# A change to a kernel

A Trainium2 kernel in Tile for eight cores. Each change is traced through the code before it is run; then its result is given, and at the end why.

## The reference

~~~python
import math
import jax, jax.numpy as jnp
from jax import lax
import numpy as np
D_MODEL = 1024
BATCH = 1
SEQ = 1024
DEPTH = 2
N_MIXERS = 2
EXPAND = 2
D_INNER = EXPAND * D_MODEL
CONF_KERNEL = 31
HEADDIM = 64
SSD_HEADS = D_INNER // HEADDIM
SSD_GROUPS = 4
D_STATE = 128
SSD_CONV = 5
CHUNK = 128
SSD_CONV_DIM = D_INNER + 2 * SSD_GROUPS * D_STATE
SSD_IN = D_INNER + SSD_CONV_DIM + 2 * SSD_HEADS
N_CONF_LAYERS = (DEPTH + 1) // 2
N_SSD_LAYERS = DEPTH // 2
EPS = 1e-5
kernel_name = "bidir_conformer_ssd_hybrid"
def rmsnorm(x, w):
    xf = x.astype(jnp.float32)
    y = xf * lax.rsqrt(jnp.mean(xf * xf, axis=-1, keepdims=True) + EPS)
    return (y * w.astype(jnp.float32)).astype(x.dtype)
def layernorm(x, w, b):
    xf = x.astype(jnp.float32)
    mu = jnp.mean(xf, axis=-1, keepdims=True)
    xc = xf - mu
    var = jnp.mean(xc * xc, axis=-1, keepdims=True)
    y = xc * lax.rsqrt(var + EPS)
    return (y * w.astype(jnp.float32) + b.astype(jnp.float32)).astype(x.dtype)
def dwconv_centred(x, w, b):
    width, ch = w.shape
    pad = (width - 1) // 2
    y = lax.conv_general_dilated(
        x, w[:, None, :].astype(x.dtype), window_strides=(1,), padding=[(pad, pad)],
        dimension_numbers=("NWC", "WIO", "NWC"), feature_group_count=ch)
    return y + b.astype(x.dtype)
def conformer_mixer(h, w_in, dw_w, dw_b, ln_w, ln_b, w_out):
    proj = h @ w_in
    v, g, z = jnp.split(proj, 3, axis=-1)
    u = v * jax.nn.sigmoid(g)
    u = dwconv_centred(u, dw_w, dw_b)
    u = layernorm(u, ln_w, ln_b)
    u = jax.nn.silu(u) * jax.nn.silu(z)
    return u @ w_out
def ssd_chunked(x, dt, A, B, C):
    in_dtype = x.dtype
    f32 = jnp.float32
    x, dt, A, B, C = (t.astype(f32) for t in (x, dt, A, B, C))
    b, s, H, P = x.shape
    G, N = B.shape[2], B.shape[3]
    hpg = H // G
    nc = s // CHUNK
    xdt = (x * dt[..., None]).reshape(b, nc, CHUNK, G, hpg, P)
    a = (dt * A).reshape(b, nc, CHUNK, G, hpg)
    a = jnp.transpose(a, (0, 3, 4, 1, 2))
    Bc = B.reshape(b, nc, CHUNK, G, N)
    Cc = C.reshape(b, nc, CHUNK, G, N)
    acs = jnp.cumsum(a, axis=-1)
    diff = acs[..., :, None] - acs[..., None, :]
    mask = jnp.tril(jnp.ones((CHUNK, CHUNK), dtype=bool))
    Lmat = jnp.where(mask, jnp.exp(jnp.where(mask, diff, 0.0)), 0.0)
    CB = jnp.einsum("bclgn,bcsgn->bgcls", Cc, Bc)
    M = CB[:, :, None] * Lmat
    y_diag = jnp.einsum("bghcls,bcsghp->bclghp", M, xdt)
    decay_states = jnp.exp(acs[..., -1:] - acs)
    states = jnp.einsum("bclgn,bghcl,bclghp->bcghpn", Bc, decay_states, xdt)
    chunk_decay = jnp.exp(acs[..., -1])
    def step(hstate, inp):
        dec, st = inp
        return hstate * dec[..., None, None] + st, hstate
    h0 = jnp.zeros((b, G, hpg, P, N), f32)
    _, state_in = lax.scan(step, h0, (jnp.moveaxis(chunk_decay, 3, 0), jnp.moveaxis(states, 1, 0)))
    state_in = jnp.moveaxis(state_in, 0, 1)
    y_off = jnp.einsum("bclgn,bcghpn,bghcl->bclghp", Cc, state_in, jnp.exp(acs))
    y = (y_diag + y_off).reshape(b, s, H, P)
    return y.astype(in_dtype)
def ssd_mixer(h, w_in, conv_w, conv_b, dt_bias, A_log, D_skip, norm_w, w_out):
    b, s, _ = h.shape
    proj = h @ w_in
    z = proj[..., :D_INNER]
    xBC = proj[..., D_INNER:D_INNER + SSD_CONV_DIM]
    dt_raw = proj[..., D_INNER + SSD_CONV_DIM:]
    xBC = jax.nn.silu(dwconv_centred(xBC, conv_w, conv_b))
    xs = xBC[..., :D_INNER].reshape(b, s, SSD_HEADS, HEADDIM)
    Bm = xBC[..., D_INNER:D_INNER + SSD_GROUPS * D_STATE].reshape(b, s, SSD_GROUPS, D_STATE)
    Cm = xBC[..., D_INNER + SSD_GROUPS * D_STATE:].reshape(b, s, SSD_GROUPS, D_STATE)
    dt = jax.nn.softplus(dt_raw.reshape(b, s, 2, SSD_HEADS).astype(jnp.float32)
                         + dt_bias.astype(jnp.float32))
    A = -jnp.exp(A_log.astype(jnp.float32))
    y_fwd = ssd_chunked(xs, dt[:, :, 0], A[0], Bm, Cm)
    flip = lambda t: jnp.flip(t, axis=1)
    y_bwd = flip(ssd_chunked(flip(xs), flip(dt[:, :, 1]), A[1], flip(Bm), flip(Cm)))
    y = y_fwd + y_bwd + xs * D_skip[:, None].astype(xs.dtype)
    y = y.reshape(b, s, D_INNER)
    y = rmsnorm(y * jax.nn.silu(z), norm_w)
    return y @ w_out
def setup_float32(seed: int = 0) -> dict:
    key = jax.random.key(0)
    ks = jax.random.split(key, 20)
    f32 = jnp.float32
    NC, NS = N_CONF_LAYERS, N_SSD_LAYERS
    x = jax.random.normal(ks[0], (BATCH, SEQ, D_MODEL), f32)
    norm_w = 1.0 + 0.02 * jax.random.normal(ks[1], (DEPTH, D_MODEL), f32)
    final_norm_w = 1.0 + 0.02 * jax.random.normal(ks[2], (D_MODEL,), f32)
    cm_w_in = jax.random.normal(ks[3], (NC, D_MODEL, 3 * D_INNER), f32) * D_MODEL ** -0.5
    cm_dw_w = jax.random.normal(ks[4], (NC, CONF_KERNEL, D_INNER), f32) * CONF_KERNEL ** -0.5
    cm_dw_b = 0.02 * jax.random.normal(ks[5], (NC, D_INNER), f32)
    cm_ln_w = 1.0 + 0.02 * jax.random.normal(ks[6], (NC, D_INNER), f32)
    cm_ln_b = 0.02 * jax.random.normal(ks[7], (NC, D_INNER), f32)
    cm_w_out = jax.random.normal(ks[8], (NC, D_INNER, D_MODEL), f32) * D_INNER ** -0.5
    ssd_w_in = jax.random.normal(ks[9], (NS, D_MODEL, SSD_IN), f32) * D_MODEL ** -0.5
    ssd_conv_w = jax.random.normal(ks[10], (NS, SSD_CONV, SSD_CONV_DIM), f32) * SSD_CONV ** -0.5
    ssd_conv_b = 0.02 * jax.random.normal(ks[11], (NS, SSD_CONV_DIM), f32)
    u = jax.random.uniform(ks[12], (NS, 2, SSD_HEADS), f32)
    dt0 = jnp.exp(u * (math.log(0.1) - math.log(0.001)) + math.log(0.001))
    ssd_dt_bias = dt0 + jnp.log(-jnp.expm1(-dt0))
    ssd_A_log = jnp.log(jax.random.uniform(ks[13], (NS, 2, SSD_HEADS), f32, 1.0, 16.0))
    ssd_D = 1.0 + 0.1 * jax.random.normal(ks[14], (NS, SSD_HEADS), f32)
    ssd_norm_w = 1.0 + 0.02 * jax.random.normal(ks[15], (NS, D_INNER), f32)
    ssd_w_out = jax.random.normal(ks[16], (NS, D_INNER, D_MODEL), f32) * D_INNER ** -0.5
    return {"x": x, "norm_w": norm_w, "final_norm_w": final_norm_w,
            "cm_w_in": cm_w_in, "cm_dw_w": cm_dw_w, "cm_dw_b": cm_dw_b,
            "cm_ln_w": cm_ln_w, "cm_ln_b": cm_ln_b, "cm_w_out": cm_w_out,
            "ssd_w_in": ssd_w_in, "ssd_conv_w": ssd_conv_w, "ssd_conv_b": ssd_conv_b,
            "ssd_dt_bias": ssd_dt_bias, "ssd_A_log": ssd_A_log, "ssd_D": ssd_D,
            "ssd_norm_w": ssd_norm_w, "ssd_w_out": ssd_w_out}
def reference_float32(x, norm_w, final_norm_w, cm_w_in, cm_dw_w, cm_dw_b, cm_ln_w, cm_ln_b, cm_w_out,
              ssd_w_in, ssd_conv_w, ssd_conv_b, ssd_dt_bias, ssd_A_log, ssd_D, ssd_norm_w, ssd_w_out):
    h = x
    for i in range(DEPTH):
        hn = rmsnorm(h, norm_w[i])
        j = i // N_MIXERS
        if i % N_MIXERS == 0:
            out = conformer_mixer(hn, cm_w_in[j], cm_dw_w[j], cm_dw_b[j], cm_ln_w[j], cm_ln_b[j], cm_w_out[j])
        else:
            out = ssd_mixer(hn, ssd_w_in[j], ssd_conv_w[j], ssd_conv_b[j], ssd_dt_bias[j], ssd_A_log[j],
                            ssd_D[j], ssd_norm_w[j], ssd_w_out[j])
        h = h + out
    return rmsnorm(h, final_norm_w)
_drawn_inputs = setup_float32
def setup_float32(seed=0):
    import zlib
    import numpy as np
    out = dict(_drawn_inputs(seed))
    spreads = {}
    factors = {'final_norm_w': 2.783,
     'cm_dw_b': 3.303,
     'cm_ln_w': 5.369,
     'cm_ln_b': 6.457,
     'ssd_conv_b': 2.683,
     'ssd_norm_w': 3.952}
    for name, (base, spread) in spreads.items():
        noise = np.random.default_rng([zlib.crc32(name.encode()), seed]).standard_normal(out[name].shape)
        drawn = base * np.exp(spread * noise) if base else spread * noise
        out[name] = __import__('jax').numpy.asarray(drawn.astype(out[name].dtype))
    for name, factor in factors.items():
        out[name] = (out[name] * factor).astype(out[name].dtype)
    return out
def setup_inputs():
    return {k: jnp.asarray(v).astype(jnp.bfloat16) for k, v in setup_float32(0).items()}
def reference(**inputs):
    out = reference_float32(**{k: v.astype(jnp.float32) for k, v in inputs.items()})
    return jax.tree.map(lambda v: v.astype(jnp.bfloat16), out)
~~~

## The kernel

This version passes the check below. Parts that the changes do not touch are left out, as marked.

~~~python
from contextlib import ExitStack
import concourse.bass as bass
from concourse import mybir
from concourse.replica_groups import PhysicalAddress, get_dma_mask_from_physical, logical_to_physical_core_id
BF = mybir.dt.bfloat16
F32 = mybir.dt.float32
ACT = mybir.ActivationFunctionType
ALU = mybir.AluOpType
ENG = mybir.EngineType
G = [list(range(8))]
EPS = 1e-5
def input_shard_spec():
    return {}
def kernel(tc, ins, outs):
    nc = tc.nc
    x = ins["x"][0]
    out = outs[0][0]
    sdma = nc.sync.dma_start
    gdma = nc.gpsimd.dma_start
    with (
        tc.sbuf_pool(name="const", bufs=1) as cp,
        tc.sbuf_pool(name="big", bufs=1) as bp,
        tc.sbuf_pool(name="work", bufs=2) as wp,
        tc.psum_pool(name="psum", bufs=1) as pp,
        tc.tile_pool(name="dram", bufs=1, space=bass.MemoryType.DRAM) as dp,
        ExitStack() as order,
    ):
        def k4(name, shape):
            return bp.tile(shape, BF, name=name, tag="k4", bufs=7)
        def k2(name, shape):
            return bp.tile(shape, BF, name=name, tag="k2", bufs=10)
        def k8(name, shape):
            return bp.tile(shape, BF, name=name, tag="k8", bufs=4)
        def ps_mm(name="mm"):
            return pp.tile([128, 512], F32, name=name, tag="mm", bufs=4)
        def ps_acc(name="acc"):
            return pp.tile([128, 512], F32, name=name, tag="acc", bufs=2)
        def ps_tp(name="tp"):
            return pp.tile([128, 1024], BF, name=name, tag="tp", bufs=2)
# ... lines 40 to 54 left out
        dww = cp.tile([32, 256], BF, name="dww")
        nc.vector.memset(dww[:], 0.0)
        sdma(out=dww[0:31, :], in_=ins["cm_dw_w"][0][:, bass.ds(pid * 256, 256)])
        vec = cp.tile([38, 128], BF, name="vec")
# ... lines 59 to 69 left out
        rowb = cp.tile([128, 5, 4], BF, name="rowb")
# ... lines 71 to 73 left out
        warm = cp.tile([128, 512], BF, name="warm")
        nc.vector.memset(warm[:], 0.5)
        def keep_warm(n):
            ps = pp.tile([128, 512], F32, name="wps", tag="tp", bufs=2)
            for _ in range(n):
                nc.tensor.matmul(ps[:], lhsT=warm[:, 0:128], rhs=warm[:], start=True, stop=True)
        keep_warm(15)
        onesf = cp.tile([128, 128], F32, name="onesf")
        nc.gpsimd.memset(onesf[:], 1.0)
        identf = cp.tile([128, 128], F32, name="identf")
        nc.gpsimd.affine_select(out=identf[:], in_=onesf[:], compare_op=ALU.is_equal, fill=0.0, base=0,
                                pattern=[[-1, 128]], channel_multiplier=1)
        ident = cp.tile([128, 128], BF, name="ident")
        nc.vector.tensor_copy(out=ident[:], in_=identf[:])
        mhalf = cp.tile([128, 8], F32, name="mhalf")
        nc.gpsimd.memset(mhalf[:], -0.5)
        vecn = cp.tile([16, 128], BF, name="vecn")
        gdma(out=vecn[:], in_=ins["norm_w"].rearrange("l (k p) -> (l k) p", p=128))
        onemean = cp.tile([128, 1], BF, name="onemean")
        nc.vector.memset(onemean[:], 1.0 / 2048)
        onesb = cp.tile([128, 128], BF, name="onesb")
        nc.vector.memset(onesb[:], 1.0)
        hid = cp.tile([128, 32], BF, name="hid")
        nc.vector.tensor_tensor(out=hid[:], in0=ident[:, 0:32], in1=ident[:, 32:64], op=ALU.add)
        nc.vector.tensor_tensor(out=hid[:], in0=hid[:], in1=ident[:, 64:96], op=ALU.add)
        nc.vector.tensor_tensor(out=hid[:], in0=hid[:], in1=ident[:, 96:128], op=ALU.add)
        nc.vector.tensor_scalar(out=hid[:], in0=hid[:], scalar1=0.5, scalar2=None, op0=ALU.mult)
        ss = cp.tile([128, 8], F32, name="ss")
        rs = cp.tile([128, 8], F32, name="rs")
        dgx = k2("dgx", [128, 8, 128])
        hnT = [k8(f"hnT{h}", [128, 8, 512]) for h in range(2)]
        def sq_x(i):
            nc.scalar.activation(out=junk[:], in_=xt[i][:, 0, :], func=ACT.Square, accum_out=ss[:, 2 * i:2 * i + 1])
            nc.vector.scalar_tensor_tensor(out=h1[:], in0=xt[i][:, 1, :], scalar=1.0, in1=xt[i][:, 1, :], op0=ALU.mult, op1=ALU.mult,
                                           accum_out=ss[:, 2 * i + 1:2 * i + 2])
        def fin_x(i):
            sl = slice(2 * i, 2 * i + 2)
            nc.vector.tensor_scalar(out=rs[:, sl], in0=ss[:, sl], scalar1=1.0 / 1024, scalar2=EPS, op0=ALU.mult, op1=ALU.add)
            nc.gpsimd.tensor_tensor(out=rs[:, sl], in0=rs[:, sl], in1=mhalf[:, 0:2], op=ALU.pow)
        def dg_x(i):
            for t in (2 * i, 2 * i + 1):
                nc.vector.tensor_scalar(out=dgx[:, t, :], in0=ident[:], scalar1=rs[:, t:t + 1], scalar2=None, op0=ALU.mult)
        junk = wp.tile([128, 1024], BF, name="junk", tag="junk", bufs=1)
        h1 = bp.tile([128, 1024], F32, name="h1")
        def xpose(half):
            for k in range(8):
                ps = ps_mm("tx")
                for t in range(4):
                    i = 4 * half + t
                    nc.tensor.matmul(ps[:, t * 128:(t + 1) * 128], lhsT=xt[i // 2][:, i % 2, k * 128:(k + 1) * 128],
                                     rhs=dgx[:, i, :], start=True, stop=True)
                if k % 2 == 0:
                    nc.vector.tensor_scalar(out=hnT[half][:, k, :], in0=ps[:], scalar1=vn[:, k:k + 1], scalar2=None, op0=ALU.mult)
                else:
                    nc.scalar.activation(out=hnT[half][:, k, :], in_=ps[:], func=ACT.Copy, scale=vn[:, k:k + 1])
        def proj(w, cb, half):
            ps = ps_mm()
            for k in range(8):
                nc.tensor.matmul(ps[:], lhsT=w[:, k, cb * 128:(cb + 1) * 128], rhs=hnT[half][:, k, :], start=(k == 0), stop=(k == 7))
            return ps
        upad = []
        for cb in range(2):
            u = k2(f"upad{cb}", [128, 1056])
            nc.vector.memset(u[:, 0:15], 0.0)
            nc.vector.memset(u[:, 1039:1056], 0.0)
            upad.append(u)
        def glu(cb, half, between=None):
            pv = proj(wv[0], cb, half)
            if between:
                between()
            pg = proj(wv[1], cb, half)
            th = wp.tile([128, 512], BF, name="th", tag="th")
            nc.scalar.activation(out=th[:], in_=pg[:], func=ACT.Tanh, scale=0.5)
            nc.vector.scalar_tensor_tensor(out=upad[cb][:, 15 + half * 512:15 + half * 512 + 512], in0=th[:], scalar=1.0,
                                           in1=pv[:], op0=ALU.add, op1=ALU.mult)
# ... lines 149 to 156 left out
        vn = cp.tile([128, 16], F32, name="vn")
# ... lines 158 to 165 left out
        trile = cp.tile([128, 128], F32, name="trile")
        nc.gpsimd.affine_select(out=trile[:], in_=onesf[:], compare_op=ALU.is_ge, fill=0.0, base=0,
                                pattern=[[1, 128]], channel_multiplier=-1)
        trige = cp.tile([128, 128], F32, name="trige")
        nc.gpsimd.affine_select(out=trige[:], in_=onesf[:], compare_op=ALU.is_ge, fill=0.0, base=0,
                                pattern=[[-1, 128]], channel_multiplier=1)
        mask2 = cp.tile([128, 2, 128], BF, name="mask2")
        nc.gpsimd.tensor_copy(out=mask2[:, 0, :], in_=trile[:])
        nc.gpsimd.tensor_copy(out=mask2[:, 1, :], in_=trige[:])
        lsel = cp.tile([128, 2, 128], BF, name="lsel")
        nc.gpsimd.tensor_scalar(out=lsel[:], in0=mask2[:], scalar1=-1.0, scalar2=1.0, op0=ALU.mult, op1=ALU.add)
        glu(0, 0)
        glu(1, 0, between=lambda: xpose(1))
        vps = ps_tp("vps")
        nc.tensor.transpose(vps[:, 0:38], vec[:], ident[0:38, 0:38])
        vc = cp.tile([128, 38], F32, name="vc")
# ... lines 182 to 186 left out
        dwT = cp.tile([128, 2, 32], BF, name="dwT")
        nc.vector.tensor_copy(out=dwT[:], in_=dps[:, 0:64].rearrange("p (a b) -> p a b", a=2))
        dwst = cp.tile([128, 2, 4, 8], BF, name="dwst")
        for cb in range(2):
            for q in range(4):
                for cg in range(4):
                    nc.gpsimd.tensor_copy(out=dwst[32 * q:32 * q + 32, cb, cg, :], in_=dwT[32 * cg:32 * cg + 32, cb, 8 * q:8 * q + 8])
        wd = bp.tile([128, 2, 32, 32], BF, name="wd", tag="k5", bufs=1)
        for cb in range(2):
            nc.gpsimd.tensor_tensor(
                out=wd[:, cb],
                in0=dwst[:, cb].rearrange("p g i -> p (g i)").unsqueeze(2).broadcast_to([128, 32, 32]),
                in1=hid[:].unsqueeze(1).broadcast_to([128, 32, 32]), op=ALU.mult)
        wo1 = bp.tile([128, 16, 1024], BF, name="wo1", tag="k32", bufs=1)
        wo1src = ins["cm_w_out"][0].rearrange("(k p) n -> p k n", p=128)
        usts = [k8(f"ust{cb}", [128, 4, 1032]) for cb in range(2)]
        uds = [[dp.tile([128, w], BF, name=f"ud{cb}{i}") for i, w in enumerate((527, 529))] for cb in range(2)]
        def bounce(cb, part):
            sdma(out=uds[cb][part][:], in_=upad[cb][:, 527 * part:527 + 529 * part])
        def spread(cb, part):
            for q in range(4):
                e = 527 - 8 * q
                dst, src = (usts[cb][32 * q:32 * q + 32, :, 0:e], uds[cb][0][:, 8 * q:527]) if part == 0 else (
                    usts[cb][32 * q:32 * q + 32, :, e:1032], uds[cb][1][:, 0:1032 - e])
                sdma(out=dst, in_=src.rearrange("(g c) t -> c g t", c=32))
        def wo1_load(c):
            sdma(out=wo1[:, 4 * c:4 * c + 4, :], in_=wo1src[:, 4 * c:4 * c + 4, :])
        xown = bp.tile([128, 1024], BF, name="xown")
        sdma(out=xown[:], in_=x[bass.ds(pid * 128, 128), :])
        win2 = ins["ssd_w_in"][0].rearrange("(k p) n -> p k n", p=128)
        wbc = bp.tile([128, 8, 128], BF, name="wbc")
        wx = bp.tile([128, 8, 256], BF, name="wx")
        wzd = bp.tile([128, 8, 264], BF, name="wzd")
# ... lines 220 to 242 left out
        rowf = cp.tile([128, 20], F32, name="rowf")
        nc.vector.tensor_copy(out=rowf[:], in_=rowb[:].rearrange("p a b -> p (a b)"))
        arow = cp.tile([128, 8], F32, name="arow")
        nc.scalar.activation(out=arow[:], in_=rowf[:, 8:16], func=ACT.Exp)
        nc.vector.tensor_scalar(out=arow[:], in0=arow[:], scalar1=-1.0, scalar2=None, op0=ALU.mult)
        zs = [k2(f"zs{cb}", [128, 8, 128]) for cb in range(2)]
        us = [k2(f"us{cb}", [128, 8, 128]) for cb in range(2)]
        zr = [k2(f"zr{cb}", [128, 8, 128]) for cb in range(2)]
        ur = [k2(f"ur{cb}", [128, 8, 128]) for cb in range(2)]
        dgw = k4("dgw", [128, 16, 128])
        for i in range(16):
            nc.vector.tensor_scalar(out=dgw[:, i, :], in0=ident[:], scalar1=vc[:, i:i + 1], scalar2=None, op0=ALU.mult)
        def zproj(cb, half):
            pz = proj(wv[2], cb, half)
            nc.scalar.activation(out=zs[cb][:, half * 4:half * 4 + 4, :], in_=pz[:].rearrange("p (s t) -> p s t", s=4), func=ACT.Silu)
        def conv31(cb):
            for half in range(2):
                ps = ps_acc("cv")
                for i in range(8):
                    for cg in range(4):
                        nc.tensor.matmul(ps[32 * cg:32 * cg + 32, :], lhsT=wd[:, cb, cg * 8 + i, :],
                                         rhs=usts[cb][:, cg, half * 512 + i:half * 512 + i + 512],
                                         start=(i == 0), stop=(i == 7), tile_position=(0, 32 * cg))
                nc.scalar.activation(out=us[cb][:, half * 4:half * 4 + 4, :], in_=ps[:].rearrange("p (s t) -> p s t", s=4),
                                     func=ACT.Identity, bias=vc[:, 18 + cb:19 + cb])
# ... lines 268 to 271 left out
        conv31(1)
        usq = [k2(f"usq{cb}", [128, 8, 128]) for cb in range(2)]
        stl = cp.tile([128, 8, 4], F32, name="stl")
        str_ = cp.tile([128, 8, 4], F32, name="str_")
        epsr = cp.tile([128, 8, 4], F32, name="epsr")
        nc.vector.memset(epsr[:], 0.0)
        nc.vector.memset(epsr[:].rearrange("p s (c k) -> p (s c) k", k=2)[:, :, 1:2], EPS / 16)
        mrc = cp.tile([128, 128], BF, name="mrc")
# ... lines 280 to 282 left out
        for cb in range(2):
            for half in range(2):
                sl = slice(4 * half, 4 * half + 4)
                nc.vector.tensor_tensor(out=usq[cb][:, sl, :], in0=us[cb][:, sl, :], in1=us[cb][:, sl, :], op=ALU.mult)
        for cb in range(2):
            for j in range(8):
                for kind, src in enumerate((us, usq)):
                    o = 4 * j + 2 * cb + kind
                    nc.tensor.matmul(mps[:, o:o + 1], lhsT=src[cb][:, j, :], rhs=onemean[:], start=True, stop=True)
        nc.vector.tensor_tensor(out=stl[:], in0=mps[:, 0:32].rearrange("p (s t) -> p s t", t=4), in1=epsr[:], op=ALU.add)
        zproj(1, 1)
        keep_warm(2)
        with tc.collective(replica_groups=G, shared_outs=[t[:] for t in zr + ur] + [str_[:]], sems=5) as cc:
            parts = [(zr[0], zs[0]), (ur[0], us[0]), (ur[1], us[1]), (str_, stl), (zr[1], zs[1])]
            def send(i):
                r, m = parts[i]
                return cc.remote_dma_broadcast_einops(r[:], m[:], remote_sem=cc.sems[i], rearrange="R p S t -> S p R t")
            incs = [send(i) for i in range(4)]
            cc.wait_inc(cc.sems[3], incs[3], acquire=[str_[:]])
            lst = cp.tile([128, 4], F32, name="lst")
            nc.vector.reduce_sum(out=lst[:, 0:2], in_=str_[:].rearrange("p r (c k) -> p k (r c)", k=2), axis=mybir.AxisListType.X)
            nc.vector.scalar_tensor_tensor(out=lst[:, 2:3], in0=lst[:, 0:1], scalar=lst[:, 0:1], in1=lst[:, 1:2], op0=ALU.mult, op1=ALU.subtract)
            nc.vector.tensor_scalar(out=lst[:, 2:3], in0=lst[:, 2:3], scalar1=-1.0, scalar2=EPS, op0=ALU.mult, op1=ALU.max)
            nc.gpsimd.tensor_tensor(out=lst[:, 3:4], in0=lst[:, 2:3], in1=mhalf[:, 0:1], op=ALU.pow)
            incs.append(send(4))
            for i in (0, 1, 2, 4):
                cc.wait_inc(cc.sems[i], incs[i], acquire=[parts[i][0][:]])
        dgl = cp.tile([128, 128], BF, name="dgl")
        nc.vector.tensor_scalar(out=dgl[:], in0=ident[:], scalar1=lst[:, 3:4], scalar2=None, op0=ALU.mult)
        nc.vector.scalar_tensor_tensor(out=mrc[:, 0:1], in0=lst[:, 0:1], scalar=-1.0, in1=lst[:, 3:4], op0=ALU.mult, op1=ALU.mult)
        sb2 = ps_mm("sb2")
        nc.tensor.matmul(sb2[:, 0:128], lhsT=onesb[:], rhs=dgl[:], start=True, stop=True)
        rstd = cp.tile([128, 128], BF, name="rstd")
# ... lines 316 to 318 left out
        mrow = cp.tile([128, 128], BF, name="mrow")
# ... lines 320 to 323 left out
        dg = bp.tile([128, 3, 5, 128], BF, name="dg", tag="k5", bufs=1)
        for b in (2, 0, 1):
            for t in range(5):
                col = 21 + 5 * b + t
                nc.gpsimd.tensor_scalar(out=dg[:, b, t, :], in0=ident[:], scalar1=vc[:, col:col + 1], scalar2=None, op0=ALU.mult)
        yts = {}
        def ln_y(cb, q):
            yt = yts[cb, q] = wp.tile([128, 4, 128], BF, name="yt", tag="yt", bufs=4)
            nc.vector.tensor_tensor(out=yt[:], in0=ur[cb][:, 4 * q:4 * q + 4, :], in1=rstd[:].unsqueeze(1).broadcast_to([128, 4, 128]), op=ALU.mult)
        def ln_mm(cb, q):
            sl = slice(4 * q, 4 * q + 4)
            ps = ps_mm("ln")
            for j in range(4):
                s = 2 * (4 * q + j) + cb
                reg = ps[:, j * 128:(j + 1) * 128]
                nc.tensor.matmul(reg, lhsT=dgw[:, s, :], rhs=yts[cb, q][:, j, :], start=True, stop=False)
                nc.tensor.matmul(reg, lhsT=lnr[:, s * 128:(s + 1) * 128], rhs=mrow[:], start=False, stop=True)
            sg = wp.tile([128, 4, 128], BF, name="sg", tag="sg")
            nc.scalar.activation(out=sg[:], in_=ps[:].rearrange("p (a b) -> p a b", a=4), func=ACT.Silu)
            nc.vector.tensor_tensor(out=gT[:, cb, sl, :], in0=sg[:], in1=zr[cb][:, sl, :], op=ALU.mult)
        cq = [(cb, q) for cb in range(2) for q in range(2)]
        for a in cq:
# ... lines 346 to 349 left out
        def wo_mm(n, i):
            cb, r = i // 8, i % 8
            nc.tensor.matmul(po[n][:, 0:256], lhsT=gT[:, cb, r, :], rhs=wo1[:, 2 * r + cb, n * 256:(n + 1) * 256], start=(i == 0), stop=(i == 15))
        h1b = k2("h1b", [128, 1024])
        hs = [k2(f"hs{n}", [128, 2, 2, 128]) for n in range(2)]
        sq = cp.tile([128, 4], F32, name="sq")
        def h1_out(n):
            ns = slice(n * 256, (n + 1) * 256)
            nc.vector.tensor_tensor(out=h1b[:, ns], in0=po[n][:, 0:256], in1=xown[:, ns], op=ALU.add)
            nc.vector.tensor_tensor(out=h1[:, ns], in0=po[n][:, 0:256], in1=xown[:, ns], op=ALU.add)
            nc.scalar.activation(out=junk[:, 0:256], in_=h1[:, ns], func=ACT.Square, accum_out=sq[:, n:n + 1])
        def h1_t(n):
            tp = ps_tp("tph")
            for k in range(2):
                nc.tensor.transpose(tp[:, k * 128:(k + 1) * 128], h1b[:, (2 * n + k) * 128:(2 * n + k + 1) * 128], ident[:])
            nc.vector.tensor_tensor(out=hs[n // 2][:, n % 2], in0=tp[:, 0:256].rearrange("p (k t) -> p k t", k=2),
                                    in1=vn[:, 8 + 2 * n:10 + 2 * n].unsqueeze(2).broadcast_to([128, 2, 128]), op=ALU.mult)
# ... lines 367 to 375 left out
        def hrk(k):
            return hr[k // 4][:, (k % 4) // 2, :, k % 2, :]
        rsall = cp.tile([128, 8, 1], F32, name="rsall")
        rs1 = cp.tile([128, 1], F32, name="rs1")
        jb = [(half, ps_acc("pb")) for half in range(2)]
        def pj(job, n):
            half, ps = job
            for k in (2 * n, 2 * n + 1):
                nc.tensor.matmul(ps[:], lhsT=wbc[:, k, :], rhs=hrk(k)[:, half * 4:half * 4 + 4, :], start=(k == 0), stop=(k == 7))
        with tc.collective(replica_groups=G, shared_outs=[hr[0][:], hr[1][:], rsall[:]], sems=5) as cc:
            def send(n):
                return cc.remote_dma_broadcast_einops(hr[n // 2][:, n % 2], hs[n // 2][:, n % 2], remote_sem=cc.sems[n], repeat="R p k t -> S p R k t")
            incs = [send(n) for n in range(3)]
            cc.wait_inc(cc.sems[0], incs[0], acquire=[hr[0][:, 0]])
            for job in jb:
                pj(job, 0)
            h1_t(3)
            incs.append(send(3))
            rsm = cp.tile([128, 1], F32, name="rsm")
            nc.vector.reduce_sum(out=rsm[:], in_=sq[:], axis=mybir.AxisListType.X)
            nc.vector.tensor_scalar(out=rsm[:], in0=rsm[:], scalar1=1.0 / 1024, scalar2=EPS, op0=ALU.mult, op1=ALU.add)
            nc.gpsimd.tensor_tensor(out=rs1[:], in0=rsm[:], in1=mhalf[:, 0:1], op=ALU.pow)
            n2 = cc.remote_dma_broadcast_einops(rsall[:], rs1[:], remote_sem=cc.sems[4], repeat="R p f -> S p R f")
            for n in range(1, 4):
                cc.wait_inc(cc.sems[n], incs[n], acquire=[hr[n // 2][:, n % 2]])
            cc.wait_inc(cc.sems[4], n2, acquire=[rsall[:]])
        wo2 = bp.tile([128, 16, 1024], BF, name="wo2")
        nc.vector.tensor_copy(out=wo2[:, :, 0:1], in_=rsall[:, 0:1, :].broadcast_to([128, 16, 1]))
        wo2src = ins["ssd_w_out"][0].rearrange("(k p) n -> p k n", p=128)
        fnw = bp.tile([128, 1024], BF, name="fnw")
        DI = bp.tile([128, 4, 128], BF, name="DI")
        for h in range(4):
            nc.vector.tensor_scalar(out=DI[:, h, :], in0=ident[:], scalar1=rowf[:, 16 + h:17 + h], scalar2=None, op0=ALU.mult)
        zg = k4("zg", [128, 8, 256])
        rawx = k4("rawx", [128, 2, 1028])
        rawb = k2("rawb", [128, 1028])
        for b in range(2):
            nc.vector.memset(rawx[:, b, 0:2], 0.0)
# ... lines 414 to 416 left out
        dtr = cp.tile([128, 2, 8, 4], F32, name="dtr")
        def zmm(c, ps, n):
            for k in (2 * n, 2 * n + 1):
                nc.tensor.matmul(ps[:, 0:264], lhsT=hrk(k)[:, c, :], rhs=wzd[:, k, :], start=(k == 0), stop=(k == 7))
        def zout(c, ps):
            nc.vector.scalar_tensor_tensor(out=dtr[:, :, c, :], in0=ps[:, 256:264].rearrange("p (d j) -> p d j", d=2),
                                           scalar=rsall[:, c, :], in1=rowf[:, 0:8].rearrange("p (d j) -> p d j", d=2), op0=ALU.mult, op1=ALU.add)
            nc.scalar.activation(out=zg[:, c, :], in_=ps[:, 0:256], func=ACT.Silu, scale=rsall[:, c, :])
        Rd = [k8(f"Rd{d}", [128, 8, 512]) for d in range(2)]
        drs = [wp.tile([128, 128], BF, name="dr", tag="dr", bufs=8) for t in range(8)]
        for t in range(8):
            nc.vector.tensor_scalar(out=drs[t][:], in0=ident[:], scalar1=rsall[:, t, :], scalar2=None, op0=ALU.mult)
        pz = [ps_mm("pz") for c in range(4)]
        for n in range(3):
# ... lines 431 to 433 left out
            for c in range(4):
                zmm(c, pz[c], n)
        rsb = k2("rsb", [128, 1024])
        def rsrow(half):
            pr = pp.tile([128, 512], F32, name="pr", tag="tp", bufs=2)
            for t in range(4):
                nc.tensor.matmul(pr[:, t * 128:(t + 1) * 128], lhsT=onesb[:], rhs=drs[4 * half + t][:], start=True, stop=True)
            nc.scalar.activation(out=rsb[:, half * 512:(half + 1) * 512], in_=pr[:], func=ACT.Copy)
# ... lines 442 to 452 left out
        dtv = cp.tile([128, 64], F32, name="dtv")
        av = cp.tile([128, 64], F32, name="av")
        def v4(t):
            return t[:].rearrange("p (d c j) -> p d c j", d=2, c=8)
# ... lines 457 to 459 left out
        av16 = cp.tile([128, 64], BF, name="av16")
        nc.vector.tensor_copy(out=av16[:], in_=av[:])
        corder = (3, 4, 2, 5, 1, 6, 0, 7)
        def rgen(c, d, eng):
            o = 32 * d + 4 * c
            eng.tensor_tensor(out=Rd[d][:, c, :].rearrange("p (h l) -> p h l", h=4), in0=mask2[:, d, :].unsqueeze(1).broadcast_to([128, 4, 128]),
                              in1=av16[:, o:o + 4].unsqueeze(2).broadcast_to([128, 4, 128]), op=ALU.mult)
# ... lines 467 to 473 left out
        def xproj(b, half):
            ps = ps_mm("px")
            for k in range(8):
                nc.tensor.matmul(ps[:], lhsT=wx[:, k, b * 128:(b + 1) * 128], rhs=hrk(k)[:, half * 4:half * 4 + 4, :],
                                 start=(k == 0), stop=(k == 7))
            nc.vector.tensor_tensor(out=rawx[:, b, 2 + half * 512:514 + half * 512], in0=ps[:], in1=rsb[:, half * 512:(half + 1) * 512], op=ALU.mult)
        xproj(0, 0)
        pf = ps_mm("pf")
        for d in range(2):
            nc.tensor.matmul(pf[:, 32 * d:32 * d + 32], lhsT=(trile if d == 0 else trige)[:], rhs=av[:, 32 * d:32 * d + 32], start=True, stop=True)
        pt = ps_mm("pt")
        nc.tensor.matmul(pt[:, 0:64], lhsT=onesf[:], rhs=av[:], start=True, stop=True)
        Fc = cp.tile([128, 64], F32, name="Fc")
        nc.vector.tensor_copy(out=Fc[:], in_=pf[:, 0:64])
        wst = cp.tile([128, 64], F32, name="wst")
# ... lines 489 to 491 left out
        dec = cp.tile([128, 64], F32, name="dec")
        nc.scalar.activation(out=dec[:], in_=pt[:, 0:64], func=ACT.Exp)
        expF = cp.tile([128, 64], F32, name="expF")
        nc.scalar.activation(out=expF[:], in_=Fc[:], func=ACT.Exp)
        Es, Xd = {}, {}
        def expo(c):
            pD = ps_mm("pD")
            for d in range(2):
                nc.tensor.matmul(pD[:], lhsT=lsel[:, d, :], rhs=Rd[d][:, c, :], start=(d == 0), stop=(d == 1))
            E = Es[c] = wp.tile([128, 512], BF, name="E", tag="E", bufs=5)
            nc.scalar.activation(out=E[:], in_=pD[:], func=ACT.Exp)
        for c in corder[:4]:
            rgen(c, 0, nc.vector)
            rgen(c, 1, nc.gpsimd)
        bown = k2("bown", [128, 1024])
        for half in range(2):
            ps = ps_acc("cv5")
# ... lines 509 to 514 left out
        late = bp.tile([128, 12, 1024], BF, name="late", tag="k32", bufs=1)
        bcT = k4("bcT", [128, 2, 1024])
        Hin = late[:, 8:12, :].rearrange("p a (b d e) -> p (a b) d e", b=2, d=2)
        Mall = late[:, 0:8, :].rearrange("p c (d h t) -> p c d h t", d=2, h=4)
        for d in range(2):
            nc.gpsimd.memset(Hin[:, 0 if d == 0 else 7, d, :], 0.0)
        with tc.collective(replica_groups=G, shared_outs=[bcT[:]], sems=1, alternate_barrier_sems=True) as cc:
            for arm in tc.SwitchCoreId([ENG.Pool], n=128):
                for to in (arm.logical ^ 1, int(arm.logical)):
                    phys = logical_to_physical_core_id(to, arm.node_id_4)
                    pa = PhysicalAddress.from_phys(phys, node_id=arm.node_id_4)
                    cc.remote_dma(bcT[:, arm.logical % 2, :], bown[:], remote_sem=cc.sems[0], pid=pa.pnc, routing_id=pa.rid,
                                  dma_engine_mask=get_dma_mask_from_physical(arm.pa.phys, phys))
            cc.wait_inc(cc.sems[0], 32, acquire=[bcT[:]])
        for c in corder[4:]:
            rgen(c, 0, nc.vector)
            rgen(c, 1, nc.gpsimd)
        xch = k4("xch", [128, 2, 1024])
        def convx(b, half):
            ps = ps_acc("cv5x")
            for t in range(5):
                nc.tensor.matmul(ps[:], lhsT=dg[:, b, t, :], rhs=rawx[:, b, half * 512 + t:half * 512 + t + 512], start=(t == 0), stop=(t == 4))
            nc.scalar.activation(out=xch[:, b, half * 512:(half + 1) * 512], in_=ps[:], func=ACT.Silu, bias=vc[:, 36 + b:37 + b])
# ... lines 538 to 540 left out
        xtm = k4("xtm", [128, 8, 256])
        btm = k2("btm", [128, 8, 128])
        cbs = k4("cbs", [128, 8, 2, 128])
        xw = [k4(f"xw{d}", [128, 8, 4, 64]) for d in range(2)]
        def cbmm(half):
            pcb = pp.tile([128, 512], F32, name="pcb", tag="tp", bufs=2)
            for i in range(4):
                cs = slice((4 * half + i) * 128, (4 * half + i + 1) * 128)
                nc.tensor.matmul(pcb[:, i * 128:(i + 1) * 128], lhsT=bcT[:, 0, cs], rhs=bcT[:, 1, cs], start=True, stop=True)
            nc.vector.tensor_tensor(out=cbs[:, 4 * half:4 * half + 4], in0=pcb[:].rearrange("p (a t) -> p a t", a=4).unsqueeze(2).broadcast_to([128, 4, 2, 128]),
                                    in1=mask2[:].unsqueeze(1).broadcast_to([128, 4, 2, 128]), op=ALU.mult)
        def mmul(c):
            nc.vector.tensor_tensor(out=Mall[:, c], in0=Es[c][:].rearrange("p (h t) -> p h t", h=4).unsqueeze(1).broadcast_to([128, 2, 4, 128]),
                                    in1=cbs[:, c].unsqueeze(2).broadcast_to([128, 2, 4, 128]), op=ALU.mult)
        def xdtm(c):
            xd = Xd[c] = wp.tile([128, 2, 4, 64], BF, name="xd", tag="xd", bufs=4)
            nc.gpsimd.tensor_tensor(out=xd[:], in0=xtm[:, c, :].rearrange("p (h e) -> p h e", h=4).unsqueeze(1).broadcast_to([128, 2, 4, 64]),
                                    in1=v4(dtv)[:, :, c, :].unsqueeze(3).broadcast_to([128, 2, 4, 64]), op=ALU.mult)
        def xtr(half):
            tpx = pp.tile([128, 1024], BF, name="tpx", tag="mm", bufs=4)
            for i in range(4):
                c = 4 * half + i
                for b in range(2):
                    o = i * 256 + b * 128
                    nc.tensor.transpose(tpx[:, o:o + 128], xch[:, b, c * 128:(c + 1) * 128], ident[:])
            nc.vector.tensor_copy(out=xtm[:, 4 * half:4 * half + 4, :], in_=tpx[:].rearrange("p (c f) -> p c f", c=4))
        def xw_fwd(lo, hi):
            nc.vector.tensor_tensor(out=xw[0][:, lo:hi].rearrange("p c h e -> p (c h) e"), in0=xtm[:, lo:hi, :].rearrange("p c (h e) -> p (c h) e", h=4),
                                    in1=wst[:, 4 * lo:4 * hi].unsqueeze(2).broadcast_to([128, 4 * (hi - lo), 64]), op=ALU.mult)
        def xw_bwd_hi(lo, hi):
            nc.vector.tensor_tensor(out=xw[1][:, lo:hi].rearrange("p c h e -> p (c h) e"), in0=xtm[:, lo:hi, :].rearrange("p c (h e) -> p (c h) e", h=4),
                                    in1=wst[:, 32 + 4 * lo:32 + 4 * hi].unsqueeze(2).broadcast_to([128, 4 * (hi - lo), 64]), op=ALU.mult)
        def xw_bwd(c):
            o = 32 + 4 * c
            nc.gpsimd.tensor_tensor(out=xw[1][:, c], in0=xtm[:, c, :].rearrange("p (h e) -> p h e", h=4),
                                    in1=wst[:, o:o + 4].unsqueeze(2).broadcast_to([128, 4, 64]), op=ALU.mult)
        sbw = [bp.tile([128, 256], BF, name=f"sbw{i}", tag="sbw", bufs=3) for i in range(7)]
        Sps = {}
        def smm(step, d, ps):
            c = step if d == 0 else 7 - step
            nc.tensor.matmul(ps[:, 0:256], lhsT=btm[:, c, :], rhs=xw[d][:, c].rearrange("p h e -> p (h e)"), start=True, stop=True)
        def state(step):
            Sps[step] = ps_mm("sS") if step < 4 else pp.tile([128, 512], F32, name="sS", tag="tp", bufs=2)
            smm(step, 0, Sps[step])
        def state_b(step):
            ps = pp.tile([128, 512], F32, name="sT", tag="tp", bufs=2)
            smm(step, 1, ps)
            dst = Hin[:, 6, 1, :] if step == 0 else sbw[step][:]
            nc.scalar.activation(out=dst, in_=ps[:, 0:256], func=ACT.Copy)
        Dh = {}
        def chain(step, d):
            eng = nc.vector if d == 0 else nc.gpsimd
            c = step if d == 0 else 7 - step
            cn = c + 1 if d == 0 else c - 1
            o = 32 * d + 4 * c
            if step == 0:
                if d == 0:
                    nc.vector.tensor_copy(out=Hin[:, 1, 0, :], in_=Sps[0][:, 0:256])
                return
            dh = wp.tile([128, 256], BF, name=f"dh{d}", tag=f"dh{d}", bufs=1)
            Dh[step, d] = dh
            eng.tensor_tensor(out=dh[:].rearrange("p (h e) -> p h e", h=4), in0=Hin[:, c, d, :].rearrange("p (h e) -> p h e", h=4),
                              in1=dec[:, o:o + 4].unsqueeze(2).broadcast_to([128, 4, 64]), op=ALU.mult)
            if d == 1:
                chain2(step, d)
        def chain2(step, d):
            eng = nc.vector if d == 0 else nc.gpsimd
            cn = step + 1 if d == 0 else 6 - step
            eng.tensor_tensor(out=Hin[:, cn, d, :], in0=Dh[step, d][:], in1=Sps[step][:, 0:256] if d == 0 else sbw[step][:], op=ALU.add)
        ysd = k4("ysd", [128, 8, 2, 128])
        ysum = cp.tile([128, 8], F32, name="ysum")
        Ops, Y2, YG = {}, {}, {}
        SEQ = """X5 B1 T2 T3 f2 i4 S0 S1 S2 S3 H0 h1 B2 g7 k1 h2 B3 X3 E1 k2 h3 W3
               O3 E6 Y3 k3 M1 X2 T4 S4 B4 h4
               O4 D3 E0 W2 Y4 k4 M6 Z3 T5 S5 B5 h5
               O2 D4 F3 E7 W1 Y2 k5 Z4 X1 T6 S6 B6 h6
               O5 D2 F4 X6 Y5 k6 M0 Z2
               O1 D5 F2 X0 Y1 M7 Z5
               O6 D1 F5 X7 Y6 Z1
               O0 D6 F1 Y0 Z6
               O7 D0 F6 Y7 Z0
               D7 F0 Z7 F7"""
        def outp(c):
            cs = slice(c * 128, (c + 1) * 128)
            pyo = ps_mm("pyo")
            nc.tensor.matmul(pyo[:], lhsT=bcT[:, 1, cs], rhs=Hin[:, c].rearrange("p d e -> p (d e)"), start=True, stop=True)
            pyd = ps_acc("pyd")
            Ops[c] = (pyo, pyd)
        def yoff(c):
            yo = Y2[c] = wp.tile([128, 2, 4, 64], BF, name="yo", tag="yo")
            nc.vector.tensor_tensor(out=yo[:], in0=Ops[c][0][:].rearrange("p (d h e) -> p d h e", d=2, h=4),
                                    in1=v4(expF)[:, :, c, :].unsqueeze(3).broadcast_to([128, 2, 4, 64]), op=ALU.mult)
        def ydiag(c):
            pyd = Ops[c][1]
            for h in range(4):
                hs_ = slice(h * 64, (h + 1) * 64)
                nc.tensor.matmul(pyd[:, hs_], lhsT=DI[:, h, :], rhs=xtm[:, c, hs_], start=True, stop=False)
                for d in range(2):
                    nc.tensor.matmul(pyd[:, hs_], lhsT=Mall[:, c, d, h, :], rhs=Xd[c][:, d, h, :], start=False, stop=False)
                for d in range(2):
                    nc.tensor.matmul(pyd[:, hs_], lhsT=ident[:], rhs=Y2[c][:, d, h, :], start=False, stop=(d == 1))
        def yfin(c):
            yg = YG[c] = wp.tile([128, 256], BF, name="yg", tag="yg", bufs=4)
            nc.vector.tensor_tensor(out=yg[:], in0=Ops[c][1][:, 0:256], in1=zg[:, c, :], op=ALU.mult)
        def ytr(c):
            yg = YG[c]
            jk = wp.tile([128, 256], BF, name="jk", tag="jk", bufs=1)
            nc.scalar.activation(out=jk[:], in_=yg[:], func=ACT.Square, accum_out=ysum[:, c:c + 1])
            pyt = ps_tp("pyt")
            for b in range(2):
                nc.tensor.transpose(pyt[:, b * 128:(b + 1) * 128], yg[:, b * 128:(b + 1) * 128], ident[:])
            for b in range(2):
                nc.scalar.activation(out=ysd[:, c, b, :], in_=pyt[:, b * 128:(b + 1) * 128], func=ACT.Copy, scale=snw[:, b:b + 1])
        order.close()
        order.enter_context(tc.manual_schedule(engines=man | {ENG.DVE}))
        tpb = ps_tp("tpb")
        for c in range(8):
            nc.tensor.transpose(tpb[:, c * 128:(c + 1) * 128], bcT[:, 0, c * 128:(c + 1) * 128], ident[:])
        nc.vector.tensor_copy(out=btm[:], in_=tpb[:].rearrange("p (c t) -> p c t", c=8))
        cbmm(0)
        cbmm(1)
        convx(0, 1)
        convx(1, 1)
        convx(0, 0)
        for c in corder[:4]:
            mmul(c)
        xtr(1)
        xw_bwd_hi(6, 8)
        xdtm(4)
        xw_bwd_hi(4, 6)
        convx(1, 0)
        state_b(0)
        state_b(1)
        xtr(0)
        ops = {"S": state, "T": state_b, "E": expo, "X": xdtm, "M": mmul, "O": outp, "Y": yoff, "D": ydiag, "Z": yfin, "F": ytr, "W": xw_bwd,
               "H": lambda i: chain(i, 0), "B": lambda i: chain(i, 1), "f": lambda i: xw_fwd(0, i), "i": lambda i: xw_fwd(2, i), "h": lambda i: chain(i, 0), "k": lambda i: chain2(i, 0), "g": lambda i: xw_fwd(4, i)}
        for op in SEQ.split():
            ops[op[0]](int(op[1]))
        yr = k4("yr", [128, 8, 2, 128])
        ysr = cp.tile([128, 8], F32, name="ysr")
        with tc.collective(replica_groups=G, shared_outs=[yr[:], ysr[:]], sems=2) as cc:
            n0 = cc.remote_dma_broadcast_einops(yr[:], ysd[:], remote_sem=cc.sems[0], rearrange="R p S c t -> S p R c t")
            n1 = cc.remote_dma_broadcast_einops(ysr[:].unsqueeze(2), ysum[:].unsqueeze(2), remote_sem=cc.sems[1], rearrange="R p S t -> S p R t")
            cc.wait_inc(cc.sems[0], n0, acquire=[yr[:]])
            cc.wait_inc(cc.sems[1], n1, acquire=[ysr[:]])
        keep_warm(14)
        yrf = yr[:].rearrange("p r c t -> p (r c) t")
        pieces = [(0, 512), (512, 768), (768, 1024)]
        po = [ps_acc("pq0"), ps_acc("pq1"), ps_mm("pq2")]
        for n, (lo, hi) in enumerate(pieces):
            for s in range(16):
                nc.tensor.matmul(po[n][:, 0:hi - lo], lhsT=yrf[:, s, :], rhs=wo2[:, s, lo:hi], start=(s == 0), stop=(s == 15))
        t2 = cp.tile([128, 4], F32, name="t2")
        nc.vector.reduce_sum(out=t2[:, 0:1], in_=ysr[:], axis=mybir.AxisListType.X)
        nc.vector.tensor_scalar(out=t2[:, 0:1], in0=t2[:, 0:1], scalar1=1.0 / 2048, scalar2=EPS, op0=ALU.mult, op1=ALU.add)
        nc.gpsimd.tensor_tensor(out=t2[:, 1:2], in0=t2[:, 0:1], in1=mhalf[:, 0:1], op=ALU.pow)
        sq3 = cp.tile([128, 4], F32, name="sq3")
        ob = k2("ob", [128, 1024])
        gat = late[:, 0:7, :]
        gst = cp.tile([128, 7, 1], F32, name="gst")
        nc.vector.memset(gst[:], 1.0)
        rso = cp.tile([128, 1], F32, name="rso")
        die, far = slice(0, 3), slice(3, 7)
        def rows_out(n):
            lo, hi = pieces[n]
            nc.vector.scalar_tensor_tensor(out=h1[:, lo:hi], in0=po[n][:, 0:hi - lo], scalar=t2[:, 1:2], in1=h1[:, lo:hi], op0=ALU.mult, op1=ALU.add)
            nc.scalar.activation(out=junk[:, 0:hi - lo], in_=h1[:, lo:hi], func=ACT.Square, accum_out=sq3[:, n:n + 1])
            nc.vector.tensor_tensor(out=ob[:, lo:hi], in0=h1[:, lo:hi], in1=fnw[:, lo:hi], op=ALU.mult)
        def rstd_out():
            nc.vector.tensor_scalar(out=rso[:], in0=sq3[:, 2:3], scalar1=1.0 / 1024, scalar2=sq3[:, 3:4], op0=ALU.mult, op1=ALU.add)
            nc.gpsimd.tensor_tensor(out=rso[:], in0=rso[:], in1=mhalf[:, 0:1], op=ALU.pow)
        def store(r):
            src = ob[:] if r == 0 else gat[:, r - 1, :]
            if r == 0:
                nc.vector.tensor_scalar(out=obs[:], in0=src, scalar1=rso[:], scalar2=None, op0=ALU.mult)
                src = obs[:]
            else:
                nc.vector.tensor_scalar(out=src, in0=src, scalar1=gst[:, r - 1, :], scalar2=None, op0=ALU.mult)
            sdma(out=out[r * 128:(r + 1) * 128, :], in_=src)
        obs = k2("obs", [128, 1024])
        rows_out(0)
        with tc.collective(replica_groups=G, shared_outs=[gat, gst[:]], sems=6) as cc:
            for step in range(4):
                for arm in tc.SwitchCoreId([ENG.Pool], n=128):
                    me = arm.logical % 8
                    peers = [logical_to_physical_core_id(arm.logical - me + r, arm.node_id_4) for r in range(8)]
                    masks = [get_dma_mask_from_physical(p, peers[0]) for p in peers]
                    bits = [sum(masks[r].bit_count() for r in g) for g in (range(1, 4), range(4, 8))]
                    to = PhysicalAddress.from_phys(peers[0], node_id=arm.node_id_4)
                    g = int(me > 3)
                    def put(dst, src, k):
                        cc.remote_dma(dst, src, remote_sem=cc.sems[2 * k + g], pid=to.pnc, routing_id=to.rid, dma_engine_mask=masks[me])
                    if me == 0:
                        if step == 0:
                            cc.wait_entry_barrier(synchronizes=[gat, gst[:]])
                        elif step > 1:
                            sl = (die, far)[step - 2]
                            for k in (0, 2):
                                cc.wait_inc(cc.sems[2 * k + step - 2], bits[step - 2], acquire=[gat[:, sl, (k // 2) * 512:(k // 2) * 512 + 512]])
                            cc.wait_inc(cc.sems[step], bits[step - 2], acquire=[gst[:, sl]])
                    elif step == 0:
                        put(gat[:, me - 1, 0:512], ob[:, 0:512], 0)
                    elif step == 1:
                        put(gat[:, me - 1, 512:1024], ob[:, 512:1024], 2)
                    elif step == 2:
                        put(gst[:, me - 1, :], rso[:], 1)
                if step == 0:
                    rows_out(1)
                    nc.vector.tensor_tensor(out=sq3[:, 3:4], in0=sq3[:, 0:1], in1=sq3[:, 1:2], op=ALU.add)
                    nc.vector.tensor_scalar(out=sq3[:, 3:4], in0=sq3[:, 3:4], scalar1=1.0 / 1024, scalar2=EPS, op0=ALU.mult, op1=ALU.add)
                    rows_out(2)
                elif step == 1:
                    rstd_out()
                    store(0)
                elif step == 2:
                    for r in range(1, 4):
                        store(r)
                else:
                    for r in range(4, 8):
                        store(r)
~~~

## The check

Each version is built for the chip and then run in the instruction-level simulator with its race detector on. The run must end, and the outputs must be finite and agree with the reference within bounds. A version can fail by a data race, a semaphore race, a deadlock, NaN or inf, wrong values, a read of memory that it has not written, or a refusal by the build. The simulator fills memory that was never written with NaN and refuses most reads of bytes that still belong to an earlier tile. Tile gives a tile its slot at its first write; tiles of one tag take their slots in the order in which the code first writes them, while other ready work may be reordered; a deadlock over slots is found when the kernel is built.

## Change 1, to the kernel above

~~~diff
--- before.py
+++ after.py
@@ -695,10 +695,8 @@
         nc.vector.tensor_scalar(out=t2[:, 0:1], in0=t2[:, 0:1], scalar1=1.0 / 2048, scalar2=EPS, op0=ALU.mult, op1=ALU.add)
         nc.gpsimd.tensor_tensor(out=t2[:, 1:2], in0=t2[:, 0:1], in1=mhalf[:, 0:1], op=ALU.pow)
         sq3 = cp.tile([128, 4], F32, name="sq3")
-        ob = k2("ob", [128, 1024])
-        gat = late[:, 0:7, :]
-        gst = cp.tile([128, 7, 1], F32, name="gst")
-        nc.vector.memset(gst[:], 1.0)
+        ob = k2("ob", [128, 1026])
+        gat = late[:].rearrange("p a f -> p (a f)")[:, 0:7 * 1026].rearrange("p (r f) -> p r f", f=1026)
         rso = cp.tile([128, 1], F32, name="rso")
         die, far = slice(0, 3), slice(3, 7)
         def rows_out(n):
@@ -708,19 +706,20 @@
             nc.vector.tensor_tensor(out=ob[:, lo:hi], in0=h1[:, lo:hi], in1=fnw[:, lo:hi], op=ALU.mult)
         def rstd_out():
             nc.vector.tensor_scalar(out=rso[:], in0=sq3[:, 2:3], scalar1=1.0 / 1024, scalar2=sq3[:, 3:4], op0=ALU.mult, op1=ALU.add)
-            nc.gpsimd.tensor_tensor(out=rso[:], in0=rso[:], in1=mhalf[:, 0:1], op=ALU.pow)
+            nc.gpsimd.tensor_tensor(out=ob[:, 1024:1026].bitcast(F32), in0=rso[:], in1=mhalf[:, 0:1], op=ALU.pow)
         def store(r):
-            src = ob[:] if r == 0 else gat[:, r - 1, :]
+            full = ob[:] if r == 0 else gat[:, r - 1, :]
+            src, sc = full[:, 0:1024], full[:, 1024:1026].bitcast(F32)
             if r == 0:
-                nc.vector.tensor_scalar(out=obs[:], in0=src, scalar1=rso[:], scalar2=None, op0=ALU.mult)
+                nc.vector.tensor_scalar(out=obs[:], in0=src, scalar1=sc, scalar2=None, op0=ALU.mult)
                 src = obs[:]
             else:
-                nc.vector.tensor_scalar(out=src, in0=src, scalar1=gst[:, r - 1, :], scalar2=None, op0=ALU.mult)
+                nc.vector.tensor_scalar(out=src, in0=src, scalar1=sc, scalar2=None, op0=ALU.mult)
             sdma(out=out[r * 128:(r + 1) * 128, :], in_=src)
         obs = k2("obs", [128, 1024])
         rows_out(0)
-        with tc.collective(replica_groups=G, shared_outs=[gat, gst[:]], sems=6) as cc:
-            for step in range(4):
+        with tc.collective(replica_groups=G, shared_outs=[gat], sems=4) as cc:
+            for step in range(3):
                 for arm in tc.SwitchCoreId([ENG.Pool], n=128):
                     me = arm.logical % 8
                     peers = [logical_to_physical_core_id(arm.logical - me + r, arm.node_id_4) for r in range(8)]
@@ -732,27 +731,23 @@
                         cc.remote_dma(dst, src, remote_sem=cc.sems[2 * k + g], pid=to.pnc, routing_id=to.rid, dma_engine_mask=masks[me])
                     if me == 0:
                         if step == 0:
-                            cc.wait_entry_barrier(synchronizes=[gat, gst[:]])
-                        elif step > 1:
-                            sl = (die, far)[step - 2]
-                            for k in (0, 2):
-                                cc.wait_inc(cc.sems[2 * k + step - 2], bits[step - 2], acquire=[gat[:, sl, (k // 2) * 512:(k // 2) * 512 + 512]])
-                            cc.wait_inc(cc.sems[step], bits[step - 2], acquire=[gst[:, sl]])
+                            cc.wait_entry_barrier(synchronizes=[gat])
+                        else:
+                            sl = (die, far)[step - 1]
+                            for k in (0, 1):
+                                cc.wait_inc(cc.sems[2 * k + step - 1], bits[step - 1], acquire=[gat[:, sl, 0:512] if k == 0 else gat[:, sl, 512:1026]])
                     elif step == 0:
                         put(gat[:, me - 1, 0:512], ob[:, 0:512], 0)
                     elif step == 1:
-                        put(gat[:, me - 1, 512:1024], ob[:, 512:1024], 2)
-                    elif step == 2:
-                        put(gst[:, me - 1, :], rso[:], 1)
+                        put(gat[:, me - 1, 512:1026], ob[:, 512:1026], 1)
                 if step == 0:
                     rows_out(1)
                     nc.vector.tensor_tensor(out=sq3[:, 3:4], in0=sq3[:, 0:1], in1=sq3[:, 1:2], op=ALU.add)
                     nc.vector.tensor_scalar(out=sq3[:, 3:4], in0=sq3[:, 3:4], scalar1=1.0 / 1024, scalar2=EPS, op0=ALU.mult, op1=ALU.add)
                     rows_out(2)
-                elif step == 1:
                     rstd_out()
                     store(0)
-                elif step == 2:
+                elif step == 1:
                     for r in range(1, 4):
                         store(r)
                 else:
~~~

### Trace

1. Hunks, in order.
 - `ob` grows from [128, 1024] to [128, 1026] in tag `k2`. `gat` becomes a view of `late` with a row pitch of 1026. `gst` and its memset to 1.0 go.
 - `rstd_out` now writes the fp32 power into `ob[:, 1024:1026].bitcast(F32)` instead of `rso`.
 - `store` takes its scalar from columns 1024:1026 of `ob` or of a `gat` row.
 - The collective has 4 semaphores instead of 6, `shared_outs=[gat]`, and three steps.
 - Core 0 waits at steps 1 and 2 on indices `2*k+step-1`. The second put carries 512:1026 with k=1, and the third put goes.
 - `rstd_out()` and `store(0)` move from step 1 to step 0; the die stores move to step 1 and the far stores to the last step.

2. Space and slots. Does a 1026-element `ob` enlarge tag `k2`? The tag is sized to its largest tile: `upad` is [128, 1056], 2112 bytes, and `ob` is 2052 bytes. There is no growth. The first-write order of `ob` (`rows_out(0)`) and `obs` (`store(0)`) is unchanged.

3. The bounds of `gat`. `late` has 12 * 1024 = 12288 elements per partition, and 7 * 1026 = 7182 are used. The old view ended at 7168, so the new one also covers the first 14 elements of `Mall[:, 7]`; `Hin` starts at 8192 and stays clear. `Mall[:, 7]` is last read by `ydiag(7)`, ahead of the collective. Core 0's opening of the collective names the enlarged range in `shared_outs=[gat]`, so those reads are inside what it covers.

4. Alignment. In a `gat` row the scalar starts at element 1026*(r-1)+1024: 1024 for r=1, 4102 for r=4, 7180 for r=7. All are even, so byte offsets 2048, 8204 and 14360 are multiples of 4. In `ob` the offset is 2048 bytes. The Trainium skill's SBUF page asks for starts at a multiple of the element size, so the fp32 views are legal. The power on GpSimd has SBUF operands only, and the DVE scalar is a [128, 1] fp32 pointer.

5. Semaphores. `put` increments `sems[2*k+g]`.
 - k=0: cores 1..3 use semaphore 0, cores 4..7 semaphore 1.
 - k=1: semaphores 2 and 3 respectively.
 - Core 0 at step 1 waits on 0 and 2 for `bits[0]`, the masks of cores 1..3; at step 2 on 1 and 3 for `bits[1]`, cores 4..7.

 Each source makes one put per semaphore, so each wait needs every contribution. The highest index is 3, inside `sems=4`. The acquired ranges 0:512 and 512:1026 together cover the scalar columns.

6. Order of the scalar. Can the second put leave before the power has written `ob[:, 1024:1026]`? `rstd_out()` is traced in step 0, after `rows_out(2)`, and the put of `ob[:, 512:1026]` is in step 1, so it reads the power's bytes and Tile records that dependence. The first put reads 0:512, disjoint from everything written after `rows_out(0)`.

 Could moving `store(0)` lock? DVE waits for the power on Pool. Pool waits for DVE's `rso`, which needs `sq3` from ACT. Pool's step 0 arm needs the entry barrier, `ob[:, 0:512]` or both, and nothing of the power or of `store(0)`. There is no cycle.

7. Cores 1..7 also run `store(1)` to `store(7)`. They never receive a `gat`, and the old `gst` memset gave them 1.0. What is their scalar now? It is two adjacent bf16 values of `Mall` read as one fp32. All chunks are written: M on 3, 4, 2, 5 before `SEQ`, and M1, M6, M0, M7 in it, so the 7182 elements are defined.

 The high half of the fp32 is a finite bf16, hence the fp32 is finite, of the size of one `Mall` entry. `Mall` is a decay factor times a masked C.B product, so the product of two such numbers does not approach bf16's range. These rows were meaningless on those cores before as well. No NaN arises here.

8. Values on core 0. `rso` is 1/1024*sq3[2] + sq3[3], with sq3[3] already holding the other two pieces and EPS. The power of it goes to the last two columns, and each row is scaled by its own core's factor. The first 1024 columns of `ob` are unchanged. The DMA has bf16 on both sides, so the four bytes travel without a cast, and the arithmetic agrees with the version before.

9. What do those four bytes look like under the type of the transfer? `put(gat[:, me - 1, 512:1026], ob[:, 512:1026], 1)` names a bf16 source and destination. Column 1025 is the high half of the fp32, an ordinary bf16. Column 1024 is the low half: sixteen low mantissa bits of an inverse square root.

 As bf16, a pattern with bits 14..7 all set is NaN or inf, one pattern in 256. Seven sending cores times 128 partitions give 896 such halves, about 3.5 expected; the chance of none is near 3 percent. The old transfer sent `rso` as F32, where the same bytes were one finite number.

10. Does that pattern matter? No arithmetic reads column 1024 alone: `store` takes `full[:, 0:1024]` as data and 1024:1026 through the F32 view, so the outputs stay finite. The check, however, also fails on NaN or inf on the way, and the transfer moves a bf16 operand holding such elements. Whether the simulator tests DMA payloads element by element in their declared type is not printed. If it does, failure is nearly certain; if it does not, nothing else found here fails.

11. Remaining places. `store` writes `gat` in place on 0:1024 and reads its scalar outside that range, so there is no overlap. No use of `gst` remains, and `rso` is still written before the power reads it.

12. Weighing. Slots, bounds, alignment, semaphore counts and ordering all close. The one open place is the fp32 factor carried inside a bf16 transfer, whose low halves almost surely include NaN or inf patterns on some core. The riskiest new access is the put of 512:1026. It is numerically sound through the F32 view in `store`, but exposed to a finiteness test made in bf16. The forecast is a narrow one for NaN or inf on the way, with a pass nearly as likely.

Verdict before the run: it produces NaN or inf (chance of passing: 48 in 100).

### Result

The version produced NaN or inf.

~~~text
concourse.bass_interp.WorkerFailure: Worker process crashed during simulation: 2 (exit code 1), 8 (exit code 1)
Worker 2 raised bass_rust.NonfiniteError: ob_2090 has 2 nan elements, 0.0030398832684824903%
(The other workers' errors are in this exception's `raised`, and on stderr.)
~~~

## Trying a fix

Steps 9 and 10 found this fault. Worker 2's `ob_2090` is the `ob` operand of the second put: 2 NaN elements among 128 * 514 = 65792 give 0.00304 percent. The repair names those same bytes as F32 on both sides.

~~~diff
--- before.py
+++ after.py
@@ -740,5 +740,5 @@
                         put(gat[:, me - 1, 0:512], ob[:, 0:512], 0)
                     elif step == 1:
-                        put(gat[:, me - 1, 512:1026], ob[:, 512:1026], 1)
+                        put(gat[:, me - 1, 512:1026].bitcast(F32), ob[:, 512:1026].bitcast(F32), 1)
                 if step == 0:
                     rows_out(1)
~~~

Under F32 each of the 257 elements is either the finite factor or two data values whose high half is a finite bf16, so none is NaN or inf. Starts at even elements keep 4-byte alignment, and counts, bytes and acquired ranges are unchanged. The risks are that the collective refuses a bitcast view of a shared output, or that finiteness is tested in the tile's own type; both seem less likely than a pass. Chance of passing: 85 in 100.

The patched version passed the check.

The run confirms that the put passes once both sides are viewed as F32, and that the collective accepts such a view of `gat`; the patched version was not run on a chip. The patch only quiets the check: the put moves the same bytes to the same places, and `store` reads them as before. It gives up no overlap and no part of the change. No other printed transfer covers column 1024.

## Why change 1 failed

The rule comes from the message: the simulator refuses NaN elements in the source of such a put, judged in the type under which the source is named, though only bytes are copied. Before the change the factor went separately as F32, with `put(gst[:, me - 1, :], rso[:], 1)`, so its low half was never an element of its own.

`store` reads column 1024 only through the F32 view, and source and destination share a dtype, so nothing is cast. On a chip the copy would move the same bytes and the outputs would be unharmed: only the checker objects.

The trace in hindsight. Step 9 decided it: it split the fp32 into halves, found that column 1024 can be NaN or inf with chance 1/256, and counted 7 × 128 = 896 halves, so about 3.5 expected. The recount agrees.

Step 10 left open whether the simulator tests a transfer's payload in its declared type, and step 12's near-even odds rested on that. The message settles it. The patched version changes only the declared type of this put and passes, which also supports the closings of slots, bounds, semaphores and order in steps 2 to 8 as far as the check reaches.

To carry over. When a change keeps an fp32 value in columns of a bf16 tile, check the declared type of every operand that covers those columns, since the simulator may judge the low half as a bf16 NaN though only bytes are copied.
